# A change to a kernel

A Trainium2 kernel in raw Bass. Each change is traced through the code before it is run; then its result is given, and at the end why.

## The inputs

From the reference program:

~~~python
D_MODEL = 1024
BATCH = 1
SEQ = 512
DEPTH = 2
N_MIXERS = 2
N_RWKV = (DEPTH + N_MIXERS - 1) // N_MIXERS
N_MLA = DEPTH // N_MIXERS
NORM_EPS = 1e-6
RWKV_HEAD = 64
RWKV_HEADS = D_MODEL // RWKV_HEAD
DECAY_LORA = 64
ICLR_LORA = 64
VRES_LORA = 32
GATE_LORA = 160
GN_EPS = 64e-5
MLA_HEADS = 16
QK_NOPE = 64
QK_ROPE = 32
V_HEAD = 64
Q_LORA = 384
KV_LORA = 256
ROPE_THETA = 10000.0
Q_BLOCK = 128
N_EXPERTS = 16
EXPERT_FF = 1024
EC_CAPACITY = 2
kernel_name = 'hybrid_rwkv7_mla_ecmoe_encoder'
~~~

The reference program's inputs, by name, type and shape:

~~~text
x: float32 [1, 512, 1024]
positions: int32 [1, 512]
norm_mix_g: float32 [2, 1024]
norm_ffn_g: float32 [2, 1024]
rw_mu: float32 [1, 6, 1024]
rw_wr: float32 [1, 1024, 1024]
rw_wk: float32 [1, 1024, 1024]
rw_wv: float32 [1, 1024, 1024]
rw_wo: float32 [1, 1024, 1024]
rw_w0: float32 [1, 2, 1024]
rw_w1: float32 [1, 2, 1024, 64]
rw_w2: float32 [1, 2, 64, 1024]
rw_a0: float32 [1, 2, 1024]
rw_a1: float32 [1, 2, 1024, 64]
rw_a2: float32 [1, 2, 64, 1024]
rw_g1: float32 [1, 1024, 160]
rw_g2: float32 [1, 160, 1024]
rw_kk: float32 [1, 1024]
rw_ka: float32 [1, 1024]
rw_rk: float32 [1, 16, 64]
rw_gn_g: float32 [1, 1024]
rw_gn_b: float32 [1, 1024]
rw_v0: float32 [0, 1024]
rw_v1: float32 [0, 1024, 32]
rw_v2: float32 [0, 32, 1024]
mla_w_in: float32 [1, 1024, 672]
mla_q_norm_g: float32 [1, 384]
mla_kv_norm_g: float32 [1, 256]
mla_w_uq: float32 [1, 384, 1536]
mla_w_ukv: float32 [1, 256, 2048]
mla_q_head_g: float32 [1, 96]
mla_k_head_g: float32 [1, 96]
mla_w_o: float32 [1, 1024, 1024]
moe_router: float32 [2, 1024, 16]
moe_w_gate: float32 [2, 16, 1024, 1024]
moe_w_up: float32 [2, 16, 1024, 1024]
moe_w_down: float32 [2, 16, 1024, 1024]
~~~

## The kernel

This version passes the check below. Parts that the changes do not touch are left out, as marked.

~~~python
from contextlib import ExitStack
import numpy as np
import concourse.bass as bass
from concourse import mybir
F32 = mybir.dt.float32
I32 = mybir.dt.int32
ALU = mybir.AluOpType
ACT = mybir.ActivationFunctionType
AX = mybir.AxisListType.X
P = 128
D = 1024
S = 512
NT = S // P
ND = D // P
# ... lines 15 to 33 left out
NE = 16
FF = 1024
CAP = 2 * S // NE
NB = 8
RING = 11
CHUNK = ND * 512
CPP = 12
V_MU, V_KK, V_KA, V_W0, V_A0, V_GNG, V_GNB, V_RK, V_N = 0, 6, 7, 8, 10, 12, 13, 14, 15
class Jobs:
    def __init__(self, order, count=(0,) * NB):
        self.at, self.count = {}, list(count)
        for name, bank in order:
# ... lines 46 to 49 left out
def trunk(nc, a):
    with ExitStack() as ctx:
        sem = lambda name: ctx.enter_context(nc.semaphore(name))
# ... lines 53 to 77 left out
        all_banks = ctx.enter_context(nc.psum_tensor("banks", [P, NB * 512], F32))
        ps = [all_banks[:, b * 512:(b + 1) * 512] for b in range(NB)]
        KEPT = 7
        RING0 = ARENA - KEPT * CHUNK
        four = lambda v: v.rearrange("p (k n) -> p k n", k=4)
        ring = [four(arena[:, RING0 + s * CHUNK:RING0 + (s + 1) * CHUNK]) for s in range(KEPT)]
        common = place(0)
        x_sb = common(NT, D)
# ... lines 86 to 88 left out
        ring += [four(hT.rearrange("p k s -> p (k s)")), four(early_tok.rearrange("p t d -> p (t d)")), four(arena[:, RING0 - CHUNK:RING0]), four(arena[:, RING0 - 2 * CHUNK:RING0 - CHUNK])]
# ... lines 90 to 159 left out
        iota_s = tiny(CAP)
# ... lines 161 to 165 left out
        xeT = moe(ND, 2 * CAP)
        pick = moe(NT, 2 * CAP)
        combT = moe(S)
        assert moe.at[0] <= RING0 - 2 * CHUNK
        over = place(AFTER_H)
        hidT = [over(ND, CAP) for _ in range(2)]
        hid = [over(512) for _ in range(2)]
        ye = over(D)
# ... lines 174 to 186 left out
        iota_i = fin(CAP).bitcast(I32)
# ... lines 188 to 229 left out
        full = [sem(f"bank_full{b}") for b in range(NB)]
        free = [sem(f"bank_free{b}") for b in range(NB)]
# ... lines 232 to 282 left out
        banks = full + free
# ... lines 284 to 288 left out
        route_sems = banks + [sq_ready, rstd_ready, h_ready, x_ready, router_ready, logit_ready, exp_ready, aff_ready, slot_ready, iota_ready]
        moe_sems = banks + [pick_ready, tanh_ready, hid_ready]
        mla_in_sems = banks + [x_squared, x_rstd, rope_ready, css_ready, crstd_ready, cnorm_ready, red_ready, trig_ready, freq_ready]
        heads_sems = banks + [keysq_ready, qkss_ready, krstd_ready, k_ready, qksq_ready, qkrstd_ready, qk_ready]
        attn_sems = heads_sems + [max_ready, prob_ready]
        arrive = sem("arrive")
        arrive_sp = sem("arrive_sp")
        go = {e: sem(f"go_{e}") for e in ("pe", "act", "dve", "sp")}
        ld_x = [sem(f"ld_x_tile{t}") for t in range(NT)]
        ld_x2 = sem("ld_x2")
        ld_gain = [sem(f"ld_gain{n}") for n in range(4)]
        ld_vec = sem("ld_vec")
        ld_lora = sem("ld_lora")
        ld_proj = {n: sem(f"ld_projection_{n}") for n in "rkv"}
        ld_low = sem("ld_low_rank")
        ld_gate = sem("ld_gate")
        y_stored, ld_y = sem("y_stored"), sem("ld_y")
        ld_wo = [sem(f"ld_wo{n}") for n in range(2)]
# ... lines 307 to 313 stand in the diff
        ld_pair2 = sem("ld_pair2")
        stored = sem("stored")
        waited, waited_sp = sem("waited"), sem("waited_sp")
        chunk_used = [sem(f"chunk_used{n}") for n in range(2)]
        h_done = [sem(f"h_done{n}") for n in range(2)]
        h_stored = [sem(f"h_stored{n}") for n in range(2)]
        hT_read = [sem(f"hT_read{n}") for n in range(2)]
        routed = [sem(f"routed{n}") for n in range(2)]
        ld_rows = [sem(f"ld_rows{n}") for n in range(2)]
        block = ctx.enter_context(nc.Block())
        def meet(eng, name):
            eng.drain().then_inc(arrive_sp if name == "sp" else arrive, 1)
            eng.wait_ge(go[name], 1)
            eng.sem_clear(go[name])
        def meet_pool(pool, used, names=("pe", "act", "dve")):
            pool.drain()
            pool.wait_ge(arrive, 3)
            pool.sem_clear(arrive)
# ... lines 332 to 343 left out
        def open_job(pe, jobs, name):
            b, n = jobs[name]
            if n > 1:
                pe.wait_ge(free[b], n - 1)
            return ps[b]
        def job_full(eng, jobs, name):
            b, n = jobs[name]
            eng.wait_ge(full[b], n)
            return ps[b]
        def job_read(eng, jobs, name):
            b, n = jobs[name]
            eng.wait_ge(free[b], n)
# ... lines 356 to 378 left out
        half = [slice(n * CH, (n + 1) * CH) for n in range(2)]
# ... lines 380 to 416 left out
        order = []
# ... lines 418 to 444 left out
        order = []
# ... lines 446 to 456 left out
        token = lambda c: slice(c * CH, (c + 1) * CH)
        def proj_piece(pe, jb, name, u, k):
# ... lines 459 to 461 left out
            b = open_job(pe, jb, (name, u)) if k == 0 else ps[jb[(name, u)][0]]
# ... lines 463 to 465 left out
        def prep_pe(pe, piece, jb, u):
# ... lines 467 to 473 left out
            if piece[0] == "wa":
                d = piece[1]
                for kind, w, src, q in (("w", w2_sl, lora_w, half[d]), ("a", a2_sl, lora_a, half[1 - d])):
                    b = open_job(pe, jb, (f"{kind}{d}", u))
                    nc.tensor.matmul(b[:, :], w[q, :], src[q, :], start=True, stop=True).then_inc(full[jb[(f"{kind}{d}", u)][0]], 1)
        def prep_act(act, piece, jb, u):
            if piece[0] == "r":
                b = job_full(act, jb, ("r", u))
                nc.scalar.copy(rT, b[:, :]).then_inc(free[jb[("r", u)][0]], 1)
            if piece[0] == "k":
# ... lines 484 to 486 left out
                nc.scalar.copy(kT, b[:, :]).then_inc(free[jb[("k", u)][0]], 1)
# ... lines 488 to 565 left out
        def start_pe(pe):
# ... lines 567 to 586 left out
            def low_rank(name, w, lo, m, src, ready, n):
                b = open_job(pe, pj, name)
                for k in range(ND):
                    pe.wait_ge(ready, n + k + 1)
                    last = nc.tensor.matmul(b[0:m, :], w[:, k, lo:lo + m], src[:, k, :], start=(k == 0), stop=(k == ND - 1))
# ... lines 592 to 621 left out
        def start_act(act):
            for t in range(NT):
                act.wait_ge(ld_x[t], 16)
                nc.scalar.activation(early_tok[:, t, :], x_sb[:, t, :], ACT.Square, accum_out=ssum[:, t:t + 1]).then_inc(sq_ready, 1)
            act.wait_ge(sq_ready, NT)
            for t in range(NT):
                for name, i, dst in (("tr", 0, hT), ("dx", 0, shift), ("dx", 1, shift)):
                    b = job_full(act, pj, (name, t, i))
                    nc.scalar.copy(dst[:, 4 * i:4 * i + 4, t * P:(t + 1) * P], b[:, :].rearrange("p (k s) -> p k s", k=4)).then_inc(free[pj[(name, t, i)][0]], 1)
# ... lines 631 to 637 left out
            nc.scalar.copy(vT, b[:, :])
            prep_act(act, ("wa", 1), pj, 0)
            prep_act(act, ("cum", 1), pj, 0)
            for name, dst, m in (("ga", gate_a, P), ("gb", gate_b, GATE - P)):
                if name == "gb":
                    b = job_full(act, pj, "gb4")
                    nc.scalar.copy(gate_four, b[:, :]).then_inc(free[pj["gb4"][0]], 1)
# ... lines 645 to 659 left out
        def start_dve(dve):
            dve.wait_ge(ld_gain[0], 16)
            for t in range(NT):
                dve.wait_ge(rstd_ready, t + 1)
                nc.vector.scalar_tensor_tensor(h_rows[:, t, :], x_sb[:, t, :], rstd4[:, t:t + 1], gain_row,
# ... lines 665 to 681 left out
            firsts, lasts = slice(P, S, P), slice(P - 1, S - P, P)
# ... lines 683 to 686 left out
            def mixed(name, dst, ks=range(ND)):
                for k in ks:
# ... lines 689 to 712 left out
        def turn(pe, name, src):
            b = open_job(pe, rj, name)
            for m in range(NT):
                last = nc.tensor.transpose(b[:, m * P:(m + 1) * P], src(m), ident[:, :])
# ... lines 717 to 765 left out
        def keys_by_values(pe, u):
            b = open_job(pe, rj, ("x0", u))
            for d in range(2):
                for m in range(NT):
                    for p in range(2):
                        for h in range(2):
                            o = (6 + h, d * NT + m)
                            last = nc.tensor.matmul(ps[o[0]][half[p ^ h], token(o[1])], MRK[d][half[p], h, m, 0, :], vtok[half[p], m, half[h]],
# ... lines 774 to 776 left out
        def part_pe(pe, t, z, k):
# ... lines 778 to 783 left out
            b = open_job(pe, rj, ("part", t, z)) if k == 0 else ps[rj[("part", t, z)][0]]
# ... lines 785 to 788 left out
        def pairs_pe(pe):
            for u in range(NPAIR):
                more = u < NPAIR - 1
                def parts(t, z, *ks):
                    for k in ks if not more else ():
# ... lines 794 to 827 left out
                for lv in range(LEVELS):
# ... lines 829 to 868 left out
                    for d in range(2):
# ... lines 870 to 875 left out
                        xs = lambda q, h, m: Xm[d][q, x_at[h, m][0] * NT + x_at[h, m][1], :]
                        us = lambda q, h, m: Um[d][q, u_at[h, m][0], u_at[h, m][1], :]
                        if lv < LAST:
                            inverse_step(pe, ("T", lv, d, u), LEVEL_PLACE[lv], KEEP, us, xs)
# ... lines 880 to 882 left out
                        inverse_step(pe, ("U", lv, d, u), LEVEL_PLACE[lv], LEVEL_PLACE[lv + 1], xs, us)
# ... lines 884 to 927 left out
                for m in range(NT):
                    for d in range(2):
                        for h in range(2):
                            last = nc.tensor.matmul(ps[4 + d][half[h], token(2 * m + d)], ktok[d][half[d], m, half[h]], vtok[half[d], m, half[h]],
# ... lines 932 to 937 left out
                for m in range(NT):
                    for d in range(2):
                        for h in range(2):
                            p = 1 - d
                            nc.tensor.matmul(ps[4 + d][half[h], token(2 * m + p)], ktok[d][half[p], m, half[h]], vtok[half[p], m, half[h]],
# ... lines 943 to 954 left out
                for m in range(NT):
                    for d in range(2):
                        for h in range(2):
                            p = 1 - d
                            last = nc.tensor.matmul(ps[4 + d][half[h], token(2 * m + p)], LRB[d][half[p], h, m, 2, :], PQ[d][half[p], h, m, 1, :],
# ... lines 960 to 965 left out
                for m in range(NT):
                    for d in range(2):
                        for h in range(2):
                            last = nc.tensor.matmul(ps[4 + d][half[h], token(2 * m + d)], LRB[d][half[d], h, m, 2, :], PQ[d][half[d], h, m, 1, :],
# ... lines 970 to 990 left out
                for n in range(1, NCH):
                    for d in range(2):
                        pe.wait_ge(state_ready[d], (NCH - 1) * u + n)
                        c = (n, NCH - 1 - n)[d]
                        if n < NCH - 1:
                            for h in range(2):
                                last = nc.tensor.matmul(ps[4 + d][half[h], token(c)], ZM[d][half[h], c % 2, c // 2, 1, :], states[half[h], d, n, :],
# ... lines 998 to 1026 left out
        def y_feature(act, bank, n, pair):
            act.wait_ge(full[bank], n)
            nc.scalar.activation(ytok_flat, ps[bank][:, :], ACT.Identity, bias=cols[:, bass.ds(pair + V_GNB * ND, 1)],
# ... lines 1030 to 1033 left out
        def pairs_act(act):
            for u in range(NPAIR):
                more = u < NPAIR - 1
                def turned(name, dst):
                    b = job_full(act, rj, (name, u))
                    nc.scalar.copy(dst, b[:, :] if len(dst.shape) == 2 else by_head(b[:, :])).then_inc(free[rj[(name, u)][0]], 1)
                def turned_heads(d):
                    job_full(act, rj, (f"at{d}", u))
                    nc.scalar.copy(AQ[d][:, :, :, 0, :], two_banks((f"at{d}", u)).rearrange("p h (m j) -> p h m j", j=CH)).then_inc(free[rj[(f"at{d}", u)][0]], 1)
# ... lines 1043 to 1052 left out
                for lv in range(LEVELS):
                    if lv == 0 and more:
                        prep_act(act, ("wa", 0), rj, u)
                    if lv == (3 if more else 2):
                        job_full(act, rj, ("x0", u))
                        for d in range(2):
                            for h in range(2):
                                last = nc.scalar.copy(AQ[d][:, h, :, 1, :], ps[6 + h][:, d * NT * CH:(d + 1) * NT * CH].rearrange("p (m j) -> p m j", j=CH))
                        last.then_inc(free[rj[("x0", u)][0]], 1)
                    for d in range(2):
                        if lv < LEVELS - 1:
                            job_full(act, rj, ("T", lv, d, u))
                            nc.scalar.copy(Tm[:, :, d, :], two_banks(("T", lv, d, u))).then_inc(free[rj[("T", lv, d, u)][0]], 1)
                        job_full(act, rj, ("U", lv, d, u))
                        nc.scalar.copy(Um[d].rearrange("p h m j -> p h (m j)"),
# ... lines 1068 to 1080 left out
                for h in range(2):
                    b = job_full(act, rj, ("PQ", 0, h, u))
                    nc.scalar.copy(PQ[0][:, h].rearrange("p m a j -> p (m a j)"), b[:, :]).then_inc(free[rj[("PQ", 0, h, u)][0]], 1)
                if more:
                    prep_act(act, ("cum", 1), rj, u)
                for n in range(NCH - 1):
# ... lines 1087 to 1091 left out
                    last = nc.scalar.activation(states[:, 1, n + 1, :], ps[rj[("N", 1, u)][0]][:, token(c)], ACT.Identity,
                                                scale=end_dec[u % 2][:, 1, c:c + 1])
                    last.then_inc(state_ready[1], 1)
                    if n == 4:
# ... lines 1096 to 1098 left out
                        nc.scalar.copy(gT, b[:, :]).then_inc(free[rj[("g", u)][0]], 1)
                act.drain().then_inc(free[rj[("N", 1, u)][0]], 1)
                if more:
                    b = job_full(act, rj, ("v", u))
                    job_read(act, rj, ("bonus", u))
                    nc.scalar.copy(vT, b[:, :]).then_inc(free[rj[("v", u)][0]], 1)
                for h in range(2):
                    b = job_full(act, rj, ("y", h, u))
                    y = b[:, 0:256].rearrange("p (t v) -> p t v", t=NT)
                    if h:
                        for q in range(2):
                            last = nc.scalar.copy(ytok[half[1 - q], :, h, :], y[half[q], :, :])
                    else:
                        last = nc.scalar.copy(ytok[:, :, h, :], y)
# ... lines 1113 to 1160 left out
        def pairs_dve(dve):
            for u in range(NPAIR):
# ... lines 1163 to 1186 left out
                def part_added(t, z):
                    b = job_full(dve, rj, ("part", t, z))
                    xs = x_sb[:, t, z * 512:(z + 1) * 512]
                    nc.vector.tensor_tensor(xs, xs, b[:, :], ALU.add).then_inc(free[rj[("part", t, z)][0]], 1)
# ... lines 1191 to 1231 left out
                for n in range(NCH - 1):
# ... lines 1233 to 1236 left out
                    nc.vector.tensor_scalar(states[:, 0, n + 1, :], ps[rj[("N", 0, u)][0]][:, token(n)], end_dec[u % 2][:, 0, n:n + 1], None,
# ... lines 1238 to 1261 left out
        order = [(("out", t, z), bank) for (t, z), bank in BEHIND_PAIRS.items()]
# ... lines 1263 to 1265 left out
        order = []
# ... lines 1267 to 1271 left out
        tile = lambda t: slice(t * P, (t + 1) * P)
        def out_pe(pe, n):
            oj = ojs[n]
            pe.wait_ge(ld_wo[n], 16)
            def out(t, z, ks=range(ND)):
                first = (EARLY if t < 2 else 0) if n == 0 else (ND - 1 if (t, z) == (0, 0) else 0)
                b = open_job(pe, oj, ("out", t, z)) if first in ks else ps[oj[("out", t, z)][0]]
                for k in ks:
# ... lines 1280 to 1282 left out
                if ND - 1 in ks:
                    last.then_inc(full[oj[("out", t, z)][0]], 1)
            def turn_x(t):
                pe.wait_ge(x_ready, t + 1)
                for i in range(2):
                    b = open_job(pe, oj, ("tr", t, i))
                    for k in range(4):
                        last = nc.tensor.transpose(b[:, tile(k)], x_sb[:, t, tile(4 * i + k)], ident[:, :])
                    last.then_inc(full[4 + i], 1)
            def logits(t):
# ... lines 1293 to 1295 left out
                for k in range(ND):
                    g = slice(k % 4 * 32, k % 4 * 32 + 32)
# ... lines 1298 to 1351 left out
        def out_act(act, n):
            oj = ojs[n]
            def square(t):
                act.wait_ge(x_ready, t + 1)
                nc.scalar.activation(h_tok[:, t, :], x_sb[:, t, :], ACT.Square, accum_out=ssum[:, t:t + 1]).then_inc(sq_ready, 1)
            def turned(t):
                b = job_full(act, oj, ("tr", t, 0))
                nc.scalar.copy(hT[:, 0:4, tile(t)], b[:, :].rearrange("p (k s) -> p k s", k=4)).then_inc(free[4], 1)
# ... lines 1360 to 1362 left out
            def logits(t):
                b = job_full(act, oj, ("lg", t))
                nc.scalar.copy(lgT[:, tile(t)], b[:, 0:P]).then_inc(free[6 + t % 2], 1)
# ... lines 1366 to 1392 left out
        def out_pool(pool, layer):
# ... lines 1394 to 1408 left out
            for t in range(NT):
# ... lines 1410 to 1413 left out
                if t == NT - 1:
                    nc.gpsimd.iota(iota_i, [[1, CAP]], base=1, channel_multiplier=0)
# ... lines 1416 to 1419 left out
                for h in range(2):
                    o = slice(h * 512, (h + 1) * 512)
                    nc.gpsimd.tensor_tensor(h_tok[:, t, o].rearrange("p (k q) -> p q k", k=4), by_row(x_sb[:, t, o]),
                                            by_row(gain_ffn[:, o]), ALU.mult)
                pool.drain().then_inc(h_ready, 1)
        def out_dve(dve, n):
# ... lines 1426 to 1428 left out
            def added(t, z):
                b = job_full(dve, oj, ("out", t, z))
                xs = x_sb[:, t, z * 512:(z + 1) * 512]
                nc.vector.tensor_tensor(xs, xs, b[:, :], ALU.add).then_inc(free[oj[("out", t, z)][0]], 1)
                if z:
                    dve.drain().then_inc(x_ready, 1)
# ... lines 1435 to 1437 left out
            added(0, 0)
            added(0, 1)
            if n == 0:
                added(1, 0)
                added(1, 1)
                turned(0)
                added(2, 0)
                added(2, 1)
                turned(1)
                added(3, 0)
                turned(2)
                added(3, 1)
            else:
                for t in range(1, NT):
                    added(t, 0)
                    turned(t - 1)
                    added(t, 1)
            turned(NT - 1)
            route_dve(dve, n)
        def load_x(sp, s, ts=range(NT)):
            v = a["x"][0].rearrange("(t p) d -> p t d", p=P)
            for t in ts:
                sp.dma_start(x_sb[:, t, :], v[:, t, :]).then_inc(s[t], 16)
        def load_gain(sp, n):
            layer, which = divmod(n, 2)
# ... lines 1463 to 1467 left out
        def route_dve(dve, layer):
# ... lines 1469 to 1486 left out
            for n in range(CAP // 8):
# ... lines 1488 to 1491 left out
            dve.drain()
            nc.vector.tensor_scalar(maskT[0:NE, :], workT[0:NE, :], 0.0, None, ALU.is_lt)
            dve.drain()
            nc.vector.tensor_tensor_scan(cumT[0:NE, :], maskT[0:NE, :], maskT[0:NE, :], 0.0, ALU.add, ALU.max)
            dve.drain()
            nc.vector.tensor_tensor(cumT[0:NE, :], cumT[0:NE, :], maskT[0:NE, :], ALU.mult).then_inc(slot_ready, 1)
            dve.wait_ge(iota_ready, 1)
            nc.vector.tensor_copy(iota_s, iota_i)
            nc.vector.tensor_copy(row_cols[:, :, :, 0], token_i.unsqueeze(2).to_broadcast([P, NT, NE // 2]))
            nc.vector.tensor_copy(row_cols[:, :, :, 1:3], aff[:, :, 0:NE].rearrange("p t (i c) -> p t i c", c=2))
            b = job_full(dve, oj, "st")
            nc.vector.tensor_copy(slot[:, :, 0:NE], b[:, 0:NT * NE].rearrange("p (t e) -> p t e", t=NT)).then_inc(free[oj["st"][0]], 1)
            dve.drain().then_inc(routed[layer], 1)
            picks(dve, 0)
        def picks(dve, first):
            ranks = iota_s.unsqueeze(1).unsqueeze(1).to_broadcast([P, NT, 2, CAP])
            of = lambda v: v[:, :, first:first + 2].unsqueeze(3).to_broadcast([P, NT, 2, CAP])
            by_expert = lambda v: v.rearrange("p t (e c) -> p t e c", e=2)
# ... lines 1510 to 1526 stand in the diff
            s = g % RING
            if g in PIECES:
                for n, ks in PIECES[g]:
                    if ks.start == k:
                        pe.wait_ge(ld_piece[n], 16 * (layer + 1))
            elif k == 0:
                pe.wait_ge(ld_chunk[s], (whole_chunks(s, g + 1) + whole_chunks(s, CPP * PAIRS) * layer) * 16)
        def rows_pe(pe, i, layer):
            xj = xjs[layer]
            pe.wait_ge(pick_ready, i + 1)
            b = open_job(pe, xj, ("rows", i))
            for t in range(NT):
                last = nc.tensor.matmul(b[:, 0:3], pick[:, t, :], row_cols[:, t, i, :], start=(t == 0), stop=(t == NT - 1))
            last.then_inc(full[2], 1)
        def gather_first_pe(pe, layer):
            xj = xjs[layer]
            pe.wait_ge(pick_ready, 1)
            pe.wait_ge(h_done[layer], NT)
            gather_half_pe(pe, 0, xj)
        def gather_half_pe(pe, z, xj):
            b = open_job(pe, xj, ("x", 0, z))
# ... lines 1548 to 1552 left out
        def combination_pe(pe, i, xj):
            b = open_job(pe, xj, ("comb", i))
# ... lines 1555 to 1557 left out
        def gather_pe(pe, i, layer):
            xj = xjs[layer]
            pe.wait_ge(ld_rows[layer], 16 * i)
            for z in range(2):
                b = open_job(pe, xj, ("x", i, z))
                for k in range(4):
                    last = nc.tensor.transpose(b[:, k * P:(k + 1) * P], xe_tok[:, (4 * z + k) * P:(4 * z + k + 1) * P], ident[:, :])
                last.then_inc(full[z], 1)
            combination_pe(pe, i, xj)
        def moe_pe(pe, layer):
            xj = xjs[layer]
            gather_first_pe(pe, layer)
            for i in range(PAIRS):
                def chunk_into(name, c, st):
                    g = i * CPP + c
                    b = open_job(pe, xj, name) if c % 2 == 0 else ps[xj[name][0]]
                    for k in range(4):
                        arrived(pe, layer, g, k)
                        for z in range(2):
                            last = nc.tensor.matmul(b[z * CAP:(z + 1) * CAP, :], st[:, k, :],
                                                    ring[g % RING][:, k, z * 512:(z + 1) * 512],
                                                    start=(c % 2 == 0 and k == 0), stop=(c % 2 == 1 and k == 3))
# ... lines 1580 to 1585 stand in the diff
                            if h:
                                gather_half_pe(pe, 1, xj)
                            else:
                                rows_pe(pe, 0, layer)
                                combination_pe(pe, 0, xj)
                            job_read(pe, xj, ("x", 0, h))
                        chunk_into(name, c + h, xeT[:, 4 * h:4 * h + 4, e * CAP:(e + 1) * CAP])
                def down(e, h):
                    chunk_into(("down", i, e), 8 + 2 * e + h, hidT[e][:, 4 * h:4 * h + 4, :])
                def turn_hidden(e):
                    pe.wait_ge(hid_ready, 2 * i + e + 1)
                    b = open_job(pe, xj, ("hid", i, e))
                    for k in range(4):
                        last = nc.tensor.transpose(b[:, k * P:(k + 1) * P], hid[e][:, k * P:(k + 1) * P], ident[:, :])
                    last.then_inc(full[7], 1)
                if i:
                    for z in range(2):
                        job_read(pe, xj, ("x", i, z))
                up_to_hidden(("gate", i, 0), 0, 0)
                up_to_hidden(("up", i, 0), 0, 2)
                up_to_hidden(("gate", i, 1), 1, 4)
                turn_hidden(0)
                up_to_hidden(("up", i, 1), 1, 6)
# ... lines 1609 to 1630 stand in the diff
                for z in range(2):
                    b = job_full(act, xj, ("x", i, z))
                    nc.scalar.copy(xeT[:, 4 * z:4 * z + 4, :].rearrange("p k s -> p (k s)"), b[:, :]).then_inc(free[z], 1)
                for e in range(2):
                    b = job_full(act, xj, ("gate", i, e))
                    if i == 0 and e == 0:
                        act.wait_ge(h_stored[layer], 16 * NT)
                    nc.scalar.activation(hid[e].rearrange("p (k q) -> p q k", k=4), by_row(b[:, :]), ACT.Tanh, scale=0.5).then_inc(tanh_ready, 1)
                for e in range(2):
# ... lines 1640 to 1645 stand in the diff
                        nc.scalar.copy(ye[e * CAP:(e + 1) * CAP, z * 512:(z + 1) * 512], b[z * CAP:(z + 1) * CAP, :])
                    act.drain().then_inc(free[5 + e], 1)
        def moe_pool(pool, layer):
            xj = xjs[layer]
            pool.wait_ge(h_stored[layer], 16 * NT)
            for i in range(1, PAIRS):
                job_read(pool, xj, ("rows", i))
                job_full(pool, xj, ("x", i - 1, 1))
                nc.gpsimd.indirect_dma_start(xe_tok, None, h_dram, bass.IndirectOffsetOnAxis(ap=row_index, axis=0)).then_inc(ld_rows[layer], 16)
        def moe_dve(dve, layer):
            xj = xjs[layer]
            def rows(i):
                b = job_full(dve, xj, ("rows", i))
                if i:
                    nc.vector.tensor_copy(row_index, b[:, 0:1])
                for e in range(2):
                    for q in half:
                        nc.vector.tensor_scalar(half_gate[q, e:e + 1], b[half[e], 1 + e:2 + e], 0.5, None, ALU.mult)
                dve.drain().then_inc(free[2], 1)
            rows(0)
            for i in range(PAIRS):
                b = job_full(dve, xj, ("comb", i))
                nc.vector.tensor_copy(combT, b[:, :]).then_inc(free[2], 1)
                for e in range(2):
                    dve.wait_ge(tanh_ready, 2 * i + e + 1)
                    own = hid[e].rearrange("p (k q) -> p q k", k=4)
                    nc.vector.scalar_tensor_tensor(own, own, 1.0, by_row(ps[3][:, :]), ALU.add, ALU.mult).then_inc(free[3], 1)
                    dve.drain()
                    b = job_full(dve, xj, ("up", i, e))
                    nc.vector.scalar_tensor_tensor(own, own, half_gate[:, e:e + 1], by_row(b[:, :]), ALU.mult, ALU.mult).then_inc(free[4], 1)
                    dve.drain().then_inc(hid_ready, 1)
                    if e == 0 and i < PAIRS - 1:
                        picks(dve, 2 * i + 2)
# ... lines 1679 to 1700 stand in the diff
            xj = xjs[layer]
            i, c = divmod(g, CPP)
            if c % 2:
                name = (("gate", i, 0), ("up", i, 0), ("gate", i, 1), ("up", i, 1), ("down", i, 0), ("down", i, 1))[c // 2]
                sp.wait_ge(full[xj[name][0]], xj[name][1])
            else:
                sp.wait_ge(chunk_used[layer], i * (CPP // 2) + c // 2 + 1)
        def load_experts(sp, layer):
            if layer == 0:
                sp.wait_ge(ydone_ready, NPAIR)
            for g in (0, 1, 2, 3, KEPT + 1, KEPT + 3) if layer == 0 else (0, 1, 2, 3, 4, KEPT + 1, KEPT + 3):
                load_chunk(sp, layer, g)
            rows = h_dram.rearrange("(t p) d -> p t d", p=P)
            def store_tokens(t):
                sp.wait_ge(h_done[layer], t + 1)
                sp.dma_start(rows[:, t, :], h_tok[:, t, :]).then_inc(h_stored[layer], 16)
            for t in range(NT - 1):
                store_tokens(t)
# ... lines 1719 to 1721 left out
            sp.wait_ge(hT_read[layer], 1)
            load_chunk(sp, layer, KEPT)
            store_tokens(NT - 1)
            sp.wait_ge(routed[layer], 1)
            load_chunk(sp, layer, KEPT + 2)
            for g in range(RING, CPP * PAIRS):
                if g not in PIECES:
                    chunk_read(sp, layer, g - RING)
                load_chunk(sp, layer, g)
        NC = (QL + KVL) // P
        WIN = QL + KVL + ROPE
        order = [("cols", 7)] + [(("tr", 0, i), i) for i in range(2)] + [(("tr", 1, i), 2 + i) for i in range(2)]
        order += [(("c", 0, 0), 4), (("c", 0, 1), 6), (("tr", 2, 0), 0), (("tr", 2, 1), 1), (("c", 1, 0), 5), (("c", 1, 1), 6)]
        order += [(("cT", 0, 0), 7), (("cT", 0, 1), 0), (("tr", 3, 0), 2), (("tr", 3, 1), 3), (("c", 2, 0), 4), (("c", 2, 1), 6)]
        order += [(("cT", 1, 0), 7), (("cT", 1, 1), 0), (("c", 3, 0), 5), (("c", 3, 1), 6)]
        order += [(("kv", 0, 0), 1), (("cT", 2, 0), 7), (("cT", 2, 1), 0), (("q", 0, 0), 2), (("cT", 3, 0), 7), (("cT", 3, 1), 0)]
        order += [(("kv", 0, 1), 3), (("q", 0, 1), 4), (("Tk", 0, 0), 5), (("Tk", 0, 1), 6), (("Tq", 0, 0), 1), (("Tq", 0, 1), 2)]
        mj = Jobs(order, xjs[0].count)
# ... lines 1740 to 1746 stand in the diff
                        last = nc.tensor.transpose(b[:, tile(k)], x_sb[:, t, tile(4 * i + k)], ident[:, :])
                    last.then_inc(full[mj[("tr", t, i)][0]], 1)
            def down(t):
                for i in range(2):
                    job_read(pe, mj, ("tr", t, i))
                for z, (lo, hi) in enumerate(((0, 512), (512, WIN))):
                    b = open_job(pe, mj, ("c", t, z))
                    for k in range(ND):
                        last = nc.tensor.matmul(b[:, 0:hi - lo], hT[:, k, tile(t)], win_sb[:, k, lo:hi], start=(k == 0), stop=(k == ND - 1))
                    last.then_inc(full[mj[("c", t, z)][0]], 1)
            def turn_c(t):
                pe.wait_ge(cnorm_ready, t + 1)
                for i, js in enumerate((range(4), range(4, NC))):
                    b = open_job(pe, mj, ("cT", t, i))
                    for n, j in enumerate(js):
                        last = nc.tensor.transpose(b[:, tile(n)], c_tok[:, t, tile(j)], ident[:, :])
                    last.then_inc(full[mj[("cT", t, i)][0]], 1)
            def heads(kind, z):
# ... lines 1765 to 1771 left out
            turn_x(0)
            turn_x(1)
            pe.wait_ge(ld_win, 16)
            down(0)
            turn_x(2)
            down(1)
            turn_c(0)
            turn_x(3)
            down(2)
            turn_c(1)
            down(3)
            pe.wait_ge(ld_pair2, 32)
            heads("kv", 0)
            turn_c(2)
            heads("q", 0)
            turn_c(3)
            heads("kv", 1)
# ... lines 1789 to 1795 stand in the diff
                for z, (lo, hi) in enumerate(((0, 512), (512, WIN))):
                    b = job_full(act, mj, ("c", t, z))
                    nc.scalar.activation(c_tok[:, t, lo:hi], b[:, 0:hi - lo], ACT.Copy, scale=rstd4[:, t:t + 1]).then_inc(free[mj[("c", t, z)][0]], 1)
                act.drain()
                nc.scalar.activation(prob[0][:, t, 0:QL], c_tok[:, t, 0:QL], ACT.Square, accum_out=ss_c[:, t:t + 1])
                nc.scalar.activation(prob[1][:, t, 0:KVL], c_tok[:, t, QL:QL + KVL], ACT.Square, accum_out=ss_c[:, NT + t:NT + t + 1])
                act.drain().then_inc(css_ready, 1)
                if t == 1:
                    act.wait_ge(red_ready, 1)
                    nc.scalar.activation(sin8.rearrange("p (t h) f -> p t h f", h=2)[:, :, 0, :], red, ACT.Sin)
                    nc.scalar.activation(cos8.rearrange("p (t h) f -> p t h f", h=2)[:, :, 0, :], ang, ACT.Sin)
                    act.drain()
                    for v in (sin8, cos8):
                        w = v.rearrange("p (t h) f -> p t h f", h=2)
                        nc.scalar.copy(w[:, :, 1, :], w[:, :, 0, :])
                    act.drain().then_inc(trig_ready, 1)
        def mla_in_pool(pool):
            pool.wait_ge(ld_mla, 16 * 8)
# ... lines 1814 to 1906 left out
        order = [(x, n % NB) for n, x in enumerate(names[:names_before_last])]
# ... lines 1908 to 1928 left out
        def keys_act(act, jobs, u, v):
            if u > 0:
                act.wait_ge(full[jobs[("Tk", u - 1, 1)][0]], jobs[("Tk", u - 1, 1)][1])
            for z in range(2):
# ... lines 1933 to 1935 left out
                nc.scalar.copy(k_tok[:, 4 * z:4 * z + 4, 0:NOPE], kv[:, :, 0:NOPE])
                nc.scalar.copy(v[:, 2 * z:2 * z + 2, :, :].rearrange("p t h v -> p (t h) v"), kv[:, :, NOPE:]).then_inc(free[jobs[("kv", u, z)][0]], 1)
        def queries_act(act, jobs, u):
            if u > 0:
                act.wait_ge(full[jobs[("Tq", u - 1, 1)][0]], jobs[("Tq", u - 1, 1)][1])
            for z in range(2):
                b = job_full(act, jobs, ("q", u, z))
                nc.scalar.activation(q_sq[:, 4 * z:4 * z + 4, :].rearrange("p g c -> p (g c)"), b[:, 0:4 * QK], ACT.Square).then_inc(qksq_ready, 1)
                nc.scalar.copy(q_tok[:, 4 * z:4 * z + 4, :].rearrange("p g c -> p (g c)"), b[:, 0:4 * QK]).then_inc(free[jobs[("q", u, z)][0]], 1)
# ... lines 1945 to 2012 left out
        def attn_pe(pe):
            for u in range(NPAIR):
                more = u < NPAIR - 1
                def first_out(ks):
                    for k in ks if not more else ():
# ... lines 2018 to 2021 left out
                        nc.tensor.matmul(ps[aj[("part", 0, 0)][0]][:, :], yT[1][:, k, tile(0)], wo_at[1][:, k, 0:512], start=(k == 0), stop=False,
# ... lines 2023 to 2059 left out
        def attn_act(act):
            for u in range(NPAIR):
# ... lines 2062 to 2076 left out
                for h in range(2):
                    for t in (0, 2):
                        b = job_full(act, aj, ("PT", u, h, t))
                        nc.scalar.copy(probT[h][:, t, :], b[:, :]).then_inc(free[aj[("PT", u, h, t)][0]], 1)
# ... lines 2081 to 2085 left out
                nc.scalar.copy(hT[:, u, :], b[:, :]).then_inc(free[aj[("o", u)][0]], 1)
# ... lines 2087 to 2207 left out
        def _(sp):
# ... lines 2209 to 2215 left out
            for at, src, n in rows:
                sp.dma_start(vec_rows[at * ND:(at + n) * ND, :], src).then_inc(ld_vec, 16)
# ... lines 2218 to 2260 left out
            last_use = lambda s: s + (CPP * PAIRS - 1 - s) // RING * RING
            for g in sorted(last_use(s) for s in (KEPT + 2, 0)):
                chunk_read(sp, 0, g)
            for at, g in ((0, a["mla_q_norm_g"][0]), (QL // P, a["mla_kv_norm_g"][0]), (NC, a["norm_mix_g"][1])):
                sp.dma_start(norm_rows[at:at + g.shape[0] // P, :], g.rearrange("(k p) -> k p", p=P)).then_inc(ld_mla, 16)
            for z, g in enumerate(("mla_q_head_g", "mla_k_head_g")):
                sp.dma_start(head_gain[:, z, :], a[g][0:1, :].to_broadcast([P, QK])).then_inc(ld_mla, 16)
                sp.dma_start(gain_cols[0:NOPE, z:z + 1], a[g][0, 0:NOPE].rearrange("(p o) -> p o", o=1), allow_slow_non_contiguous=True).then_inc(ld_mla, 16)
            sp.dma_start(pos_i, a["positions"][0].rearrange("(t p) -> p t", p=P), allow_slow_non_contiguous=True).then_inc(ld_mla, 16)
            sp.dma_start(win_sb, a["mla_w_in"][0].rearrange("(k p) n -> p k n", p=P)).then_inc(ld_win, 16)
            attn_loads(sp, 0)
            job_full(sp, mj, ("cT", NT - 1, 1))
            sp.wait_ge(rope_ready, 1)
            sp.dma_start(wo_at[1], wo[1]).then_inc(ld_wo[1], 16)
            load_gain(sp, 3)
            meet(sp, "sp")
            attn_loads(sp, 1)
            for u in range(NPAIR - 2):
                sp.wait_ge(full[aj[("q", u, 1)][0]], aj[("q", u, 1)][1])
                attn_loads(sp, u + 2)
            meet(sp, "sp")
            sp.wait_ge(ld_pair2, 32 * NPAIR)
# ... lines 2283 to 2292 stand in the diff
        'mla_w_o', 'moe_router', 'moe_w_gate', 'moe_w_up', 'moe_w_down']
def kernel(**inputs):
    import concourse.bacc as bacc
    from concourse.bass_utils import run_bass_kernel_spmd
    nc = bacc.Bacc("TRN2", target_bir_lowering=False, num_devices=1, dynamic_dma_scratch_size=4096)
    arrays, args = {}, {}
    for name in _INS:
        arrays[f"in_{name}"] = np.ascontiguousarray(inputs[name])
        args[name] = nc.dram_tensor(f"in_{name}", arrays[f"in_{name}"].shape, mybir.dt.from_np(arrays[f"in_{name}"].dtype),
                                    kind="ExternalInput").ap()
    args["out"] = nc.dram_tensor("out_dram", (1, S, D), F32, kind="ExternalOutput").ap()
    trunk(nc, args)
    r = run_bass_kernel_spmd(nc, [arrays], core_ids=[0])
    return r.results[0]["out_dram"]
~~~

## The check

Each version is built for the chip and then run in the instruction-level simulator with its race detector on. The run must end, and the outputs must be finite and agree with the reference within bounds. A version can fail by a data race, a semaphore race, a deadlock, NaN or inf, wrong values, a read of memory that it has not written, or a refusal by the build. The simulator fills memory that was never written with NaN and refuses most reads of bytes that still belong to an earlier tile.

## Change 1, to the kernel above

~~~diff
--- before.py
+++ after.py
@@ -307,7 +307,8 @@
         ld_router = [sem(f"ld_router{n}") for n in range(2)]
         ld_gcol = [sem(f"ld_gain_columns{n}") for n in range(2)]
         ld_chunk = [sem(f"ld_chunk{s}") for s in range(RING)]
-        ld_piece = [sem(f"ld_piece{n}") for n in range(6)]
+        ld_piece = [sem(f"ld_piece{n}") for n in range(16)]
+        column_half = [sem(f"column_half{l}") for l in range(2)]
         half_used = [sem(f"first_chunk_half_used{n}") for n in range(2)]
         ld_win = sem("ld_win")
         ld_mla = sem("ld_mla")
@@ -1510,17 +1511,24 @@
             nc.vector.tensor_tensor(by_expert(pick), ranks, of(slot), ALU.is_equal).then_inc(pick_ready, 1)
         PAIRS = NE // 2
         COMB = [7, 5, 6, 7, 5, 6, 7, 5]
+        LAST_COMB = [7, 2, 3, 4, 6, 5, 7, 2]
+        add_at = lambda i, j: divmod(j, 2) if i < PAIRS - 1 else (j % NT, j // NT)
         order = []
         for i in range(PAIRS):
             order += [(("rows", i), 2)]
             order += [(("x", i, 0), 0), (("x", i, 1), 1), (("comb", i), 2)]
             for e in range(2):
-                order += [(("gate", i, e), 3), (("up", i, e), 4), (("hid", i, e), 7), (("down", i, e), 5 + e)]
-            order += [(("add", i, j), COMB[j]) for j in range(8)]
+                order += [(("gate", i, e), 3), (("up", i, e), 4), (("hid", i, e), 7)]
+                order += [(("down", i, e), 5 + e)] if i < PAIRS - 1 else []
+            order += [] if i < PAIRS - 1 else [(("columns", z, e), (5, 0)[z] + e) for z in range(2) for e in range(2)]
+            order += [(("add", i, j), (COMB if i < PAIRS - 1 else LAST_COMB)[j]) for j in range(8)]
         xjs = [Jobs(order, oj.count) for oj in ojs]
         h_dram = a["out"][0]
-        FIRST_REFILL, LAST_CHUNK = RING, CPP * PAIRS - 1
-        PIECES = {FIRST_REFILL: [(0, slice(0, 2)), (1, slice(2, 4))], LAST_CHUNK: [(2 + k, slice(k, k + 1)) for k in range(4)]}
+        FIRST_REFILL, COLUMNS = RING, CPP * PAIRS - 4
+        PIECES = {FIRST_REFILL: [(0, slice(0, 2)), (1, slice(2, 4))], COLUMNS: [(2 + h, slice(4 * h, 4 * h + 4)) for h in range(2)]}
+        for c in range(1, 4):
+            PIECES[COLUMNS + c] = [(4 * c + q, slice(2 * q, 2 * q + 2)) for q in range(4)]
+        by_columns = [v.rearrange("p k (a n) -> p (k a) n", a=2) for v in ring]
         def whole_chunks(s, end):
             return len([g for g in range(s, end, RING) if g not in PIECES])
         def arrived(pe, layer, g, k):
@@ -1580,6 +1588,25 @@
                         if g == 0 and k == 1:
                             last.then_inc(half_used[layer], 1)
                     last.then_inc(full[xj[name][0]] if c % 2 else chunk_used[layer], 1)
+                def columns_into(z, e, ks):
+                    name, g = ("columns", z, e), COLUMNS + 2 * z + e
+                    b = open_job(pe, xj, name) if 0 in ks else ps[xj[name][0]]
+                    for k in ks:
+                        arrived(pe, layer, g, k)
+                        for q in range(2):
+                            last = nc.tensor.matmul(b[q * CAP:(q + 1) * CAP, 0:256], hidT[e][:, k, :],
+                                                    by_columns[g % RING][:, k, q * 256:(q + 1) * 256], start=(k == 0), stop=(k == ND - 1))
+                    if ND - 1 in ks:
+                        last.then_inc(full[xj[name][0]], 1)
+                def added(j):
+                    t, z = add_at(i, j)
+                    b = open_job(pe, xj, ("add", i, j))
+                    nc.tensor.matmul(b[:, :], combT[:, t * P:(t + 1) * P], ye[:, z * 512:(z + 1) * 512],
+                                     start=True, stop=True).then_inc(full[xj[("add", i, j)][0]], 1)
+                def columns_read(z):
+                    for e in range(2):
+                        job_read(pe, xj, ("columns", z, e))
+                    pe.wait_ge(column_half[layer], 2 * z + 2)
                 def up_to_hidden(name, e, c):
                     for h in range(2):
                         if i == 0 and c == 0:
@@ -1609,22 +1636,37 @@
                 if i < PAIRS - 1:
                     rows_pe(pe, i + 1, layer)
                 job_read(pe, xj, ("hid", i, 0))
-                down(0, 0)
+                if i < PAIRS - 1:
+                    down(0, 0)
+                    turn_hidden(1)
+                    down(0, 1)
+                    job_read(pe, xj, ("hid", i, 1))
+                    down(1, 0)
+                    down(1, 1)
+                    job_read(pe, xj, ("comb", i))
+                    gather_pe(pe, i + 1, layer)
+                    for e in range(2):
+                        job_read(pe, xj, ("down", i, e))
+                    for j in range(8):
+                        added(j)
+                    continue
+                columns_into(0, 0, range(ND))
                 turn_hidden(1)
-                down(0, 1)
                 job_read(pe, xj, ("hid", i, 1))
-                down(1, 0)
-                down(1, 1)
+                columns_into(0, 1, range(ND))
                 job_read(pe, xj, ("comb", i))
-                if i < PAIRS - 1:
-                    gather_pe(pe, i + 1, layer)
-                for e in range(2):
-                    job_read(pe, xj, ("down", i, e))
-                for j in range(8):
-                    t, z = divmod(j, 2)
-                    b = open_job(pe, xj, ("add", i, j))
-                    nc.tensor.matmul(b[:, :], combT[:, t * P:(t + 1) * P], ye[:, z * 512:(z + 1) * 512],
-                                     start=True, stop=True).then_inc(full[COMB[j]], 1)
+                columns_into(1, 0, (0, 1))
+                columns_read(0)
+                for j in (0, 1):
+                    added(j)
+                columns_into(1, 0, (2, 3, 4, 5))
+                for j in (2, 3):
+                    added(j)
+                columns_into(1, 0, (6, 7))
+                columns_into(1, 1, range(ND))
+                columns_read(1)
+                for j in range(4, 8):
+                    added(j)
         def moe_act(act, layer):
             xj = xjs[layer]
             for i in range(PAIRS):
@@ -1640,6 +1682,13 @@
                     b = job_full(act, xj, ("hid", i, e))
                     nc.scalar.copy(hidT[e].rearrange("p (z k) s -> p k z s", z=2),
                                    b[:, :].rearrange("p (k z s) -> p k z s", k=4, z=2)).then_inc(free[7], 1)
+                if i == PAIRS - 1:
+                    for z in range(2):
+                        for e in range(2):
+                            name = ("columns", z, e)
+                            b = job_full(act, xj, name)
+                            nc.scalar.copy(ye[e * CAP:(e + 1) * CAP, z * 512:z * 512 + 256], b[0:CAP, 0:256]).then_inc(free[xj[name][0]], 1)
+                    continue
                 for e in range(2):
                     b = job_full(act, xj, ("down", i, e))
                     for z in range(2):
@@ -1679,22 +1728,33 @@
                 if i < PAIRS - 1:
                     rows(i + 1)
                 for j in range(8):
-                    t, z = divmod(j, 2)
+                    t, z = add_at(i, j)
+                    for e in range(2) if i == PAIRS - 1 and t == 0 else ():
+                        b = job_full(dve, xj, ("columns", z, e))
+                        nc.vector.tensor_copy(ye[e * CAP:(e + 1) * CAP, z * 512 + 256:(z + 1) * 512], b[CAP:P, 0:256]).then_inc(column_half[layer], 1)
                     b = job_full(dve, xj, ("add", i, j))
                     xs = x_sb[:, t, z * 512:(z + 1) * 512]
-                    nc.vector.tensor_tensor(xs, xs, b[:, :], ALU.add).then_inc(free[COMB[j]], 1)
+                    nc.vector.tensor_tensor(xs, xs, b[:, :], ALU.add).then_inc(free[xj[("add", i, j)][0]], 1)
         def load_chunk(sp, layer, g):
             i, c = divmod(g, CPP)
             e, r = divmod(c, 4) if c < 8 else ((c - 8) // 2, 4 + c % 2)
+            if g >= COLUMNS:
+                z, e = divmod(c - 8, 2)
+                src = a["moe_w_down"][layer][2 * i + e].rearrange("(h p k) n -> p h k n", p=P, k=4)[:, :, :, z * 512:(z + 1) * 512]
+                chunk_read(sp, layer, g - RING)
+                for n, ks in PIECES[g]:
+                    h, k0 = divmod(ks.start, 4)
+                    sp.dma_start(by_columns[g % RING][:, ks, :], src[:, h, k0:k0 + ks.stop - ks.start, :]).then_inc(ld_piece[n], 16)
+                return
             w, h = (("moe_w_gate", 0), ("moe_w_gate", 1), ("moe_w_up", 0), ("moe_w_up", 1), ("moe_w_down", 0), ("moe_w_down", 1))[r]
             src = a[w][layer][2 * i + e, h * 512:(h + 1) * 512, :].rearrange("(p k) n -> p k n", k=4)
             if g not in PIECES:
                 sp.dma_start(ring[g % RING], src).then_inc(ld_chunk[g % RING], 16)
                 return
             for n, ks in PIECES[g]:
-                if g == FIRST_REFILL and n == 0:
+                if n == 0:
                     sp.wait_ge(half_used[layer], 1)
-                elif n < 3:
+                else:
                     chunk_read(sp, layer, g - RING)
                 sp.dma_start(ring[g % RING][:, ks, :], src[:, ks, :]).then_inc(ld_piece[n], 16)
         def chunk_read(sp, layer, g):
@@ -1740,7 +1800,7 @@
         by_block = lambda b: b[:, :].rearrange("p (k s) -> p k s", k=4)
         def mla_in_pe(pe):
             def turn_x(t):
-                job_read(pe, xjs[0], ("add", PAIRS - 1, 2 * t + 1))
+                job_read(pe, xjs[0], ("add", PAIRS - 1, NT + t))
                 for i in range(2):
                     b = open_job(pe, mj, ("tr", t, i))
                     for k in range(4):
@@ -1789,7 +1849,7 @@
             heads("q", 1)
         def mla_in_act(act):
             for t in range(NT):
-                job_read(act, xjs[0], ("add", PAIRS - 1, 2 * t + 1))
+                job_read(act, xjs[0], ("add", PAIRS - 1, NT + t))
                 nc.scalar.activation(early_tok[:, t, :], x_sb[:, t, :], ACT.Square, accum_out=ssum[:, t:t + 1]).then_inc(x_squared, 1)
             for t in range(NT):
                 act.wait_ge(x_rstd, t + 1)
@@ -2283,10 +2343,12 @@
             load_router(sp, 1)
             load_experts(sp, 1)
             o = a["out"][0].rearrange("(t p) d -> p t d", p=P)
-            for t in range(NT):
-                job_read(sp, xjs[1], ("add", PAIRS - 1, 2 * t + 1))
-                sp.dma_start(o[:, t, :], x_sb[:, t, :]).then_inc(stored, 16)
-            sp.wait_ge(stored, 16 * NT)
+            for j in range(8):
+                t, z = add_at(PAIRS - 1, j)
+                c = slice(z * 512, (z + 1) * 512)
+                job_read(sp, xjs[1], ("add", PAIRS - 1, j))
+                sp.dma_start(o[:, t, c], x_sb[:, t, c]).then_inc(stored, 16)
+            sp.wait_ge(stored, 16 * 8)
 _INS = ['x', 'positions', 'norm_mix_g', 'norm_ffn_g', 'rw_mu', 'rw_wr', 'rw_wk', 'rw_wv', 'rw_wo', 'rw_w0', 'rw_w1',
         'rw_w2', 'rw_a0', 'rw_a1', 'rw_a2', 'rw_g1', 'rw_g2', 'rw_kk', 'rw_ka', 'rw_rk', 'rw_gn_g', 'rw_gn_b',
         'mla_w_in', 'mla_q_norm_g', 'mla_kv_norm_g', 'mla_w_uq', 'mla_w_ukv', 'mla_q_head_g', 'mla_k_head_g',
~~~

### Trace

1. The diff, in order.
 - Semaphores: `ld_piece` goes from 6 to 16, and `column_half` (one per layer) is new.
 - Job table: pair 7 drops its `down` jobs, gets `columns` jobs on banks 5, 6, 0, 1, and its adds use `LAST_COMB`. `PIECES` now covers chunks 11 and 92 to 95, and `by_columns` gives views of the ring.
 - PE: `columns_into`, `added`, `columns_read`, and a separate tail for pair 7.
 - ACT and DVE: each copies half of a `columns` bank into `ye`. The DVE add order changes.
 - SP: `load_chunk` gets a branch for g >= 92, and the piece waits are reworded.
 - Later readers: `turn_x` and the squares in `mla_in` wait on add `NT + t`. The final store is eight half rows.

2. Chunk indices. `COLUMNS` is 96 - 4 = 92, so chunks 92, 93, 94, 95 sit in slots 4, 5, 6, 7. SP has c = 8..11 and `divmod(c - 8, 2)` gives (z,e) = (0,0), (0,1), (1,0), (1,1). PE uses `COLUMNS + 2 * z + e`, the same map. Piece numbers are 2 and 3 for chunk 92, then 4c+q = 4..15; sixteen semaphores suffice. Each piece has its own semaphore and one DMA per layer, so `16 * (layer + 1)` means the whole piece landed.

3. Are the weight rows permuted against `hidT`? The old source row for (h, p, k) is 512h + 4p + k. The new `"(h p k) n -> p h k n"` with p=128, k=4 gives h=2 and the same row. The destination index is 4h + k. For piece slice(6, 8), `divmod(6, 4)` is (1, 2) and `src[:, 1, 2:4, :]` fills k index 6 and 7. The ring view is [128, 4, 1024]; `"p k (a n) -> p (k a) n"` merges strides 1024 and 512 into [128, 8, 512], a legal merge. The old `down` used `hidT[e][:, 4 * h:4 * h + 4, :]`, so index 4h + k matches.

4. Refill of the slots. For g=92, `chunk_read` of 81 (i=6, c=9) waits for `("down", 6, 0)`, which exists. g=93 reads 82: `chunk_used` >= 36+5+1 = 42. g=94 reads 83: `("down", 6, 1)`. g=95 reads 84: `chunk_used` >= 43. Pair 7 now increments `chunk_used` only for c = 0, 2, 4, 6, ending at 46. Does a later wait ask for more? `last_use(9)` is 86, asking 44, and `last_use(0)` is 88, asking 45. Both are met. Lines 2218 to 2260 are left out, so other calls there cannot be read. For chunk 11, n=0 waits on `half_used` and n=1 on `chunk_read`, as before. `whole_chunks` skips every chunk in `PIECES`, matching the loads that skip `ld_chunk`.

5. The accumulation. `b[q * CAP:(q + 1) * CAP, 0:256]` puts q=0 in partitions 0 to 63 and q=1 in 64 to 127. Both use start at k=0 in one bank. The Trainium skill's PSUM page says the clear covers the bank times the quadrants written, so q=1's clear leaves q=0's bits. Columns(1,0) is split into k = (0,1), (2..5), (6,7) with adds between; those adds go to banks 7, 2, 3, 4 and not to bank 0. `0 in ks` opens once, `ND - 1 in ks` closes once.

6. Banks of pair 7, table order against issue order.
 - Bank 7: hid 0, hid 1, add 0, add 6.
 - Bank 2: rows, comb, add 1, add 7.
 - Bank 3: gate 0, gate 1, add 2. Bank 4: up 0, up 1, add 3.
 - Bank 5: columns(0,0), add 5. Bank 6: columns(0,1), add 4.
 - Banks 0 and 1: x, then columns(1,0) and columns(1,1).
 PE issues each bank's jobs in that order. Each job gives one `full` and one `free` increment. The `columns` free comes from ACT alone.

7. ACT alone frees a `columns` bank: can PE overwrite the half DVE still reads? Banks 5 and 6 are reopened by adds 5 and 4, after `columns_read(0)` with `pe.wait_ge(column_half[layer], 2 * z + 2)`, i.e. >= 2, which DVE reaches after both z=0 copies. Banks 0 and 1 are next opened by `("tr", 0, i)` in the following phase, after `columns_read(1)` required 4. `column_half` has DVE as its sole incrementer and one semaphore per layer, so no clear is needed.

8. ACT and DVE read one bank together. ACT takes `b[0:CAP, 0:256]`, quadrants 0 and 1; DVE takes `b[CAP:P, 0:256]`, quadrants 2 and 3. The same PSUM page reports different quadrants of one bank as running clean. Both wait for `full`, so no PE write is in flight there. A checker that works by whole bank on reads would object, but nothing printed shows one.

9. `ye`. ACT writes columns z*512 to z*512+255 and DVE the next 256, rows e*64 to e*64+63: disjoint, and together all of `ye`. Feature q*256 + n lands at z*512 + q*256 + n, correct. Could pair 6's adds still be reading `ye`? Both writers wait on `columns` full, and those matmuls follow pair 6's adds on PE, which the TensorE page says complete in program order. The z=1 writes touch 512..1023 while adds 0 to 3 read 0..511. The z=0 halves are complete before add 0: `job_read` of both jobs plus `column_half`.

10. Deadlock by hand. PE issues columns(0,0), hid 1, columns(0,1), two steps of columns(1,0), then waits for z=0 copies. ACT has finished both hid copies, then waits for columns(0,e). DVE has finished both `hid_ready` passes and starts j=0 with `t == 0`, copying z=0. PE then issues adds 0 to 3. DVE takes them, then at j=4, `add_at` gives (0, 1) and DVE waits for columns(1,e), which PE issues without needing anything from adds 4 to 7. ACT copies its halves, and PE proceeds. Add 6 waits for add 0's free and add 7 for add 1's, both given. SP's refills depend on work earlier than those uses. No cycle.

11. Later readers. For pair 7 j = NT + t is (t, 1), and j = t, the z=0 half, is earlier on DVE's strict FIFO. `mla_in_act` writes `early_tok` (slot 8, last chunk 85, long read). Slot 7 is `hT`; it is rewritten only after `tr` transposes, which follow columns(1,1) on PE. The `mj` counts continue from `xjs[0].count`, which includes the new jobs.

12. Final store: j=0..7 covers each (t, z) once, each waits its own add, and 8 DMAs give `16 * 8`. `h_dram` is the same tensor, but layer 1's gathers ended before pair 7's `x` jobs. `pick` and `rows` paths are unchanged.

13. Legality. Shifted partitions (b 64..127 to `ye` 0..63) already occur in `half_gate` on DVE and in the old `ye` copy on ACT. Outputs to SBUF have no PSUM write limit. Twelve more semaphores join a total that cannot be formed from the printed lines.

14. Weighing: no fault is established. The riskiest new access is DVE's read of a `columns` bank not counted in `free`; `pe.wait_ge(column_half[layer], 2 * z + 2)` closes it. What remains is unprinted uses of the changed job names or chunk counts, and a stricter view of two engines on one bank. A pass is forecast.

Verdict before the run: it passes the check (chance of passing: 88 in 100).

### Result

The version passed the check. It also gave the right result on a Trainium2 chip.

## Why change 1 passed

A near version failed with a data race:

~~~text
PsumBankConflict: PSUM bank conflict (core 0): PE WRITE(banks) and the earlier DVE READ(banks) both use PSUM bank 5, partitions 64-95, and nothing orders them: the earlier instruction is DVE instruction #897 and engine PE is only synchronized with DVE instructions through #896.
Prior Instruction I-17497 : DVE TensorCopy wait:S[bank_full5]>=57 out=[dt.float32@arena_set+14592:[[55296, 64], [1, 256]]] in=[dt.float32@banks_set+264704:[[4096, 64], [1, 256]]]  update:S[column_half0]++1
[cut]
~~~

From that version to this one:

~~~diff
--- before.py
+++ after.py
@@ -1512,5 +1512,5 @@
         PAIRS = NE // 2
         COMB = [7, 5, 6, 7, 5, 6, 7, 5]
-        LAST_COMB = [7, 0, 1, 2, 3, 4, 7, 5]
+        LAST_COMB = [7, 2, 3, 4, 6, 5, 7, 2]
         add_at = lambda i, j: divmod(j, 2) if i < PAIRS - 1 else (j % NT, j // NT)
         order = []
@@ -1521,5 +1521,5 @@
                 order += [(("gate", i, e), 3), (("up", i, e), 4), (("hid", i, e), 7)]
                 order += [(("down", i, e), 5 + e)] if i < PAIRS - 1 else []
-            order += [] if i < PAIRS - 1 else [(("columns", z, e), 5 + e) for z in range(2) for e in range(2)]
+            order += [] if i < PAIRS - 1 else [(("columns", z, e), (5, 0)[z] + e) for z in range(2) for e in range(2)]
             order += [(("add", i, j), (COMB if i < PAIRS - 1 else LAST_COMB)[j]) for j in range(8)]
         xjs = [Jobs(order, oj.count) for oj in ojs]
~~~

The rule comes from the message and the code. A PE write to a PSUM bank must be ordered after every engine that read the same quadrant of it, and `open_job` waits only for `free`. For a `columns` job only ACT's copy increments `free`; DVE's copy of `b[CAP:P, 0:256]` increments `column_half`.

The exposed place is `columns_into(1, 0, (0, 1))`, which PE issues before `columns_read(0)`. In the passing version `(5, 0)[z] + e` puts that job on bank 0, whose previous job is `("x", 7, 0)`, read and freed by ACT. Banks 5 and 6 are reopened only by adds 5 and 4, after `pe.wait_ge(column_half[layer], 2 * z + 2)`.

The near version used `5 + e` for both z. There `columns(1,0)` reopened bank 5 after ACT's `free` alone, while DVE #897, the copy that updates `column_half0`, could still be reading it. PE knew DVE only through #896. The printed part of the message names no PE instruction, but the first q=1 matmul of `columns(1,0)` is the likely one. `columns(1,1)` on bank 6 came after `columns_read(0)`.

`LAST_COMB` moved too: the near list puts add 1 on bank 0, which would fall inside the open `columns(1,0)` group once that job sits there.

The trace in hindsight. The forecast was right. Step 7 decided it: it asked whether ACT's `free` alone lets PE overwrite what DVE still reads, and closed it with the `column_half` wait, the fault the near version shows. Step 6's bank table and step 5's note that the interleaved adds avoid bank 0 complete it.

Step 4 and step 13 say which parts rest on left-out lines. Step 11 leans on DVE's strict FIFO for the earlier z=0 add.

Step 8's doubt is settled for the simulator: ACT and DVE reads in different quadrants of one bank are accepted, as the Trainium skill's PSUM page measured. The chip run also gave the right result.

To carry over. When one PSUM bank gains a second reader whose read is not counted in the bank's release semaphore, find the next PE job on that bank and check that the second reader's own semaphore is waited on before it.
